# A change to a kernel

A Trainium2 kernel in Tile for eight cores. Each change is traced through the code before it is run; then its result is given, and at the end why.

## The inputs

From the reference program:

~~~python
D_MODEL = 1024
BATCH = 1
SEQ = 1024
DEPTH = 2
LRU_WIDTH = D_MODEL
LRU_HEADS = 8
LRU_HEAD_DIM = LRU_WIDTH // LRU_HEADS
LRU_CONV = 4
LRU_C = 8.0
SC_WIDTH = D_MODEL
SC_HEADS = 8
SC_CONV = 3
POOL_WIDTH = 2 * D_MODEL
POOL_WINDOWS = (2, 4, 8, 16)
POOL_GROUPS = len(POOL_WINDOWS)
POOL_GROUP_DIM = POOL_WIDTH // POOL_GROUPS
EVEN_IN = 2 * LRU_WIDTH + 4 * SC_WIDTH
EVEN_SPLITS = (LRU_WIDTH, 2 * LRU_WIDTH, 2 * LRU_WIDTH + SC_WIDTH,
               2 * LRU_WIDTH + 2 * SC_WIDTH, 2 * LRU_WIDTH + 3 * SC_WIDTH)
N_EVEN = (DEPTH + 1) // 2
N_ODD = DEPTH // 2
EPS = 1e-6
kernel_name = "hybrid_rglru_shortconv_pool_adaln"
_drawn_inputs = setup_float32
def setup_float32(seed: int = 0) -> dict:
    key = jax.random.key(0)
    ks = jax.random.split(key, 21)
    f32 = jnp.float32
    nrm = lambda k, shape, s: jax.random.normal(k, shape, f32) * s
    d = D_MODEL
    u = jax.random.uniform(ks[12], (N_EVEN, LRU_WIDTH), f32, minval=0.9, maxval=0.999)
    return {
        "x": nrm(ks[0], (BATCH, SEQ, d), 1.0),
        "c": nrm(ks[1], (BATCH, d), 1.0),
        "norm_g": 1.0 + nrm(ks[2], (DEPTH, d), 0.05),
        "mod_w": nrm(ks[3], (DEPTH, d, 3 * d), 0.5 * d ** -0.5),
        "mod_b": nrm(ks[4], (DEPTH, 3 * d), 0.02),
        "hy_w_in": nrm(ks[5], (N_EVEN, d, EVEN_IN), d ** -0.5),
        "hy_conv_w": nrm(ks[6], (N_EVEN, LRU_CONV, LRU_WIDTH), LRU_CONV ** -0.5),
        "hy_conv_b": nrm(ks[7], (N_EVEN, LRU_WIDTH), 0.02),
        "lru_w_a": nrm(ks[8], (N_EVEN, LRU_HEADS, LRU_HEAD_DIM, LRU_HEAD_DIM), LRU_HEAD_DIM ** -0.5),
        "lru_b_a": nrm(ks[9], (N_EVEN, LRU_WIDTH), 0.02),
        "lru_w_x": nrm(ks[10], (N_EVEN, LRU_HEADS, LRU_HEAD_DIM, LRU_HEAD_DIM), LRU_HEAD_DIM ** -0.5),
        "lru_b_x": nrm(ks[11], (N_EVEN, LRU_WIDTH), 0.02),
        "lru_lambda": jnp.log(u) - jnp.log1p(-u),
        "sc_conv_w": nrm(ks[13], (N_EVEN, SC_CONV, SC_WIDTH), SC_CONV ** -0.5),
        "hy_w_out": nrm(ks[14], (N_EVEN, LRU_WIDTH + SC_WIDTH, d), (LRU_WIDTH + SC_WIDTH) ** -0.5),
        "pool_w_in": nrm(ks[15], (N_ODD, d, 2 * POOL_WIDTH), d ** -0.5),
        "pool_w_grp": nrm(ks[16], (N_ODD, POOL_GROUPS, POOL_GROUP_DIM, POOL_GROUP_DIM), POOL_GROUP_DIM ** -0.5),
        "pool_b_grp": nrm(ks[17], (N_ODD, POOL_WIDTH), 0.02),
        "pool_scale": 1.0 + nrm(ks[18], (N_ODD, POOL_WIDTH), 0.1),
        "pool_w_out": nrm(ks[19], (N_ODD, POOL_WIDTH, d), POOL_WIDTH ** -0.5),
        "final_g": 1.0 + nrm(ks[20], (d,), 0.05),
    }
def setup_float32(seed=0):
    import zlib
    import numpy as np
    out = dict(_drawn_inputs(seed))
    spreads = {}
    factors = {'hy_conv_b': 7.742,
     'lru_b_a': 64.0,
     'lru_b_x': 44.723,
     'pool_b_grp': 8.0,
     'pool_scale': 2.941}
    for name, (base, spread) in spreads.items():
        noise = np.random.default_rng([zlib.crc32(name.encode()), seed]).standard_normal(out[name].shape)
        drawn = base * np.exp(spread * noise) if base else spread * noise
        out[name] = __import__('jax').numpy.asarray(drawn.astype(out[name].dtype))
    for name, factor in factors.items():
        out[name] = (out[name] * factor).astype(out[name].dtype)
    return out
def setup_inputs():
    return {k: jnp.asarray(v).astype(jnp.bfloat16) for k, v in setup_float32(0).items()}
~~~

## The kernel

This version passes the check below. Lines that stand in the diff are not repeated here, as marked.

~~~python
# ... lines 1 to 6 stand in the diff
F32 = mybir.dt.float32
# ... lines 8 to 13 stand in the diff
        "mod_b": (None, C8),
        "hy_conv_w": (None, None, C8),
        "hy_conv_b": (None, C8),
        "lru_w_a": (None, C8, None, None),
        "lru_b_a": (None, C8),
        "lru_w_x": (None, C8, None, None),
# ... lines 20 to 41 stand in the diff
    pid = nc.partition_id()
    x_in = ins["x"][0]
    with (
# ... lines 45 to 52 stand in the diff
        nc.vector.tensor_copy(id8[:], ident[0:8, 0:8])
        sel8 = sb.tile([8, 3, 128], F32, name="sel8")
        for i in range(3):
# ... lines 56 to 154 stand in the diff
            r = sb.tile([128, 1], F32, tag=tag + "r", bufs=2, name=tag + "r")
            nc.gpsimd.tensor_tensor(out=r[:], in0=ms[:], in1=mhalf[:], op=ALU.pow)
            return r
# ... lines 158 to 183 stand in the diff
        for i in range(3):
# ... lines 185 to 196 stand in the diff
        nc.gpsimd.memset(zp[:, 0:2], 0.0)
        xc = sb.tile([128, 1024], BF, tag="xc", name="xc")
        tr = sb.tile([128, 1024], F32, tag="A", name="tr")
        ti = sb.tile([128, 1024], F32, tag="B", name="ti")
        at = sb.tile([128, 1024], F32, tag="C", name="at")
# ... lines 202 to 264 stand in the diff
                inc = cc.remote_dma_broadcast_einops(yg[:], y[:], remote_sem=cc.sems[0], rearrange="R p (S f) -> S p R f")
# ... lines 266 to 301 stand in the diff
        x1 = sb.tile([128, 1024], F32, name="x1")
        sq1 = sb.tile([128, 2], F32, name="sq1")
        for n in range(2):
            nc.vector.tensor_tensor(out=x1[:, S(n)], in0=o0[n][:], in1=gate0[:, S(n)], op=ALU.mult)
            nc.vector.tensor_tensor(out=x1[:, S(n)], in0=x1[:, S(n)], in1=xo[:, S(n)], op=ALU.add)
# ... lines 307 to 391 stand in the diff
~~~

## The check

Each version is built for the chip and then run in the instruction-level simulator with its race detector on. The run must end, and the outputs must be finite and agree with the reference within bounds. A version can fail by a data race, a semaphore race, a deadlock, NaN or inf, wrong values, a read of memory that it has not written, or a refusal by the build. The simulator fills memory that was never written with NaN and refuses most reads of bytes that still belong to an earlier tile. Tile gives a tile its slot at its first write; tiles of one tag take their slots in the order in which the code first writes them, while other ready work may be reordered; a deadlock over slots is found when the kernel is built. The race detector takes semaphore waits and drains, with what follows from them, as order. Queue order serves between TensorE's matmuls and transposes, except in the row-tile case below; on another engine it does not order a compute instruction's write after an earlier compute instruction's read, whatever the distance. It also counts as data races, when nothing orders them, two engines on one PSUM bank and 32-partition quadrant, reads included; two matmuls from different row tiles of one tiling mode into one bank and quadrant; and two Pool instructions in which different Q7 cores both read or both write the same 16 partitions, the cores being counted from each operand's start partition. A wait on an engine's compute instruction covers its earlier compute instructions. Most reads of SBUF or PSUM bytes last written under another tensor's name are refused, padding included.

## Change 1, to the kernel above

~~~diff
--- before.py
+++ after.py
@@ -1,6 +1,11 @@
 import numpy as np
 from concourse import mybir, masks
 import concourse.bass as bass
+from concourse.libnrt import (
+    PhysicalAddress,
+    get_dma_mask_from_physical,
+    logical_to_physical_core_id,
+)
 AF = mybir.ActivationFunctionType
 ALU = mybir.AluOpType
 BF = mybir.dt.bfloat16
@@ -8,6 +13,8 @@
 G8 = [list(range(8))]
 C8 = ("core_a", "core_b", "hbm")
 WINDOWS = (2, 4, 8, 16)
+SYNC = mybir.DependencyInfo(mybir.DependencyClass.Sync, mybir.DependencyReason.DATA)
+NOSYNC = mybir.DependencyInfo(mybir.DependencyClass.NoSync, mybir.DependencyReason.DATA)
 def input_shard_spec():
     return {
         "mod_w": (None, None, C8),
@@ -20,22 +27,44 @@
         "lru_b_x": (None, C8),
         "lru_lambda": (None, C8),
         "sc_conv_w": (None, None, C8),
+        "pool_w_grp": (None, "hbm", None, None),
+        "pool_b_grp": (None, "hbm"),
+        "pool_scale": (None, "hbm"),
+        "pool_w_out": (None, "hbm", None),
     }
 def band_table():
-    t = np.zeros((8, 128, 4 * 128 + 4 * 16), np.float32)
+    t = np.zeros((8, 128, 640), np.float32)
     for r in range(8):
-        for k, w in enumerate(WINDOWS):
-            for i in range(128):
-                s = r * 128 + i
-                n = min(s + 1, w)
-                for q in range(s - n + 1, s + 1):
-                    j = q - r * 128
-                    if j >= 0:
-                        t[r, j, k * 128 + i] += 1.0 / n
-                    else:
-                        t[r, (r - 1) * 16 + 16 + j, 512 + k * 16 + i] += 1.0 / n
-                t[r, i, k * 128 + i] -= 1.0
+        half = r % 2
+        for s in range(2):
+            tile = r if s == 0 else r ^ 1
+            for g in range(2):
+                w = WINDOWS[2 * half + g]
+                for i in range(128):
+                    q1 = tile * 128 + i
+                    n = min(q1 + 1, w)
+                    for q in range(q1 - n + 1, q1 + 1):
+                        j = q - tile * 128
+                        sg = s * 2 + g
+                        if j >= 0:
+                            t[r, j, sg * 128 + i] += 1.0 / n
+                        elif tile % 2:
+                            t[r, 128 + j, 512 + sg * 16 + i] += 1.0 / n
+                        else:
+                            t[r, ((r - r % 2) - 2 + half) * 16 + 16 + j, 576 + sg * 16 + i] += 1.0 / n
+                    t[r, i, sg * 128 + i] -= 1.0
     return t
+def pair_arm(arm):
+    me = arm.pa.phys
+    pd = me ^ 1
+    return PhysicalAddress.from_phys(pd), get_dma_mask_from_physical(me, pd)
+def root_arm(arm):
+    rank = arm.logical % 8
+    me = logical_to_physical_core_id(arm.logical % 128, arm.node_id_4, trn_type="TRN2")
+    pd = logical_to_physical_core_id((arm.logical - rank) % 128, arm.node_id_4, trn_type="TRN2")
+    pa = arm.pa
+    dst = PhysicalAddress.from_phys(pa.phys - me + pd)
+    return rank, dst, (get_dma_mask_from_physical(me, pd) if rank else 0xFFFF)
 def kernel(tc, ins, outs):
     nc = tc.nc
     table = nc.inline_tensor(band_table(), name="band_table")
@@ -45,8 +74,81 @@
         tc.sbuf_pool(name="sb", bufs=1) as sb,
         tc.psum_pool(name="ps", bufs=1) as psp,
     ):
-        def ps(tag, shape, dt, bufs):
-            return psp.tile(shape, dt, tag=tag, bufs=bufs, name=tag)
+        def ps(tag, shape, dt=F32):
+            return psp.tile(shape, dt, tag=tag, bufs={"pj": 4, "gt": 2, "cc": 2}[tag], name=tag)
+        chain = []
+        def ld(out, in_, depth=3):
+            i = nc.sync.dma_start(out=out, in_=in_)
+            if len(chain) >= depth:
+                tc.add_manual_dep(i.ins, chain[-depth].name, SYNC, reason="bounded load queue")
+            chain.append(i.ins)
+            return i
+        vecA = sb.tile([32, 128], BF, name="vecA")
+        vecB = sb.tile([64, 128], BF, name="vecB")
+        nc.vector.memset(vecA[:], 0.0)
+        nc.vector.memset(vecB[:], 0.0)
+        rows = {}
+        def vrow(name, r0, ap, n, eng):
+            v = vecA if r0 < 32 else vecB
+            eng.dma_start(out=v[r0 % 32:r0 % 32 + n, :] if r0 < 32 else v[r0 - 32:r0 - 32 + n, :], in_=ap)
+            rows[name] = r0
+        vrow("c", 0, ins["c"].rearrange("o (k p) -> (o k) p", p=128), 8, nc.scalar)
+        vrow("lam", 8, ins["lru_lambda"][:, :], 1, nc.scalar)
+        mw0 = sb.tile([128, 8, 384], BF, tag="mw", name="mw0")
+        nc.sync.dma_start(out=mw0[:], in_=ins["mod_w"][0].rearrange("(k p) c -> p k c", p=128))
+        vrow("ng", 9, ins["norm_g"].rearrange("l (k p) -> (l k) p", p=128), 16, nc.scalar)
+        mb = sb.tile([1, 2, 384], BF, name="mb")
+        nc.scalar.dma_start(out=mb[:], in_=ins["mod_b"].rearrange("(o l) c -> o l c", o=1))
+        xt = sb.tile([128, 8, 1024], BF, tag="xt", name="xt")
+        xr = x_in.rearrange("(t p) d -> p t d", p=128)
+        nc.sync.dma_start(out=xt[:, 0:2], in_=xr[:, 0:2])
+        nc.sync.dma_start(out=xt[:, 2:4], in_=xr[:, 2:4])
+        win = sb.tile([128, 6, 8, 128], BF, tag="win", name="win")
+        wv = ins["hy_w_in"][0].rearrange("(k p) (j c) -> p j k c", p=128, j=6)
+        def ld_win(j):
+            nc.sync.dma_start(out=win[:, j], in_=wv[:, j, :, bass.ds(pid * 128, 128)])
+        ld_win(0)
+        vrow("cw", 32, ins["hy_conv_w"][0], 4, nc.sync)
+        vrow("cb", 36, ins["hy_conv_b"][:, :], 1, nc.sync)
+        vrow("ba", 37, ins["lru_b_a"][:, :], 1, nc.sync)
+        vrow("bx", 38, ins["lru_b_x"][:, :], 1, nc.sync)
+        vrow("sw", 39, ins["sc_conv_w"][0], 3, nc.sync)
+        ld_win(3)
+        wa = sb.tile([128, 2, 128], BF, name="wa")
+        nc.sync.dma_start(out=wa[:, 0], in_=ins["lru_w_a"][0, 0])
+        nc.sync.dma_start(out=wa[:, 1], in_=ins["lru_w_x"][0, 0])
+        nc.sync.dma_start(out=xt[:, 4:6], in_=xr[:, 4:6])
+        nc.sync.dma_start(out=xt[:, 6:8], in_=xr[:, 6:8])
+        for j in (4, 1, 5, 2):
+            ld_win(j)
+        vrow("bg", 42, ins["pool_b_grp"].rearrange("o (k p) -> (o k) p", p=128), 8, nc.sync)
+        vrow("scl", 50, ins["pool_scale"].rearrange("o (k p) -> (o k) p", p=128), 8, nc.sync)
+        m1v = ins["mod_w"][1].rearrange("(k p) c -> p k c", p=128)
+        xo = sb.tile([128, 1024], BF, name="xo")
+        ld(xo[:], x_in[bass.ds(pid * 128, 128), :])
+        wo0 = sb.tile([128, 16, 1024], BF, name="wo0")
+        w0v = ins["hy_w_out"][0].rearrange("(k p) c -> p k c", p=128)
+        for q in range(16):
+            ld(wo0[:, q], w0v[:, q])
+        band = sb.tile([128, 640], BF, name="band")
+        half = pid % 2
+        pw = sb.tile([128, 2, 8, 1024], BF, name="pw")
+        pwv = ins["pool_w_in"][0].rearrange("(k p) (m c) -> p m k c", p=128, m=2)
+        fg = sb.tile([128, 1024], BF, name="fg")
+        for m in range(2):
+            for k in range(8):
+                ld(pw[:, m, k], pwv[:, m, k, bass.ds(half * 1024, 1024)])
+        wgv = ins["pool_w_grp"][0].rearrange("g (k p) c -> p (g k) c", p=128)
+        w1v = ins["pool_w_out"][0].rearrange("(k p) c -> p k c", p=128)
+        def ld_wo1():
+            wg = sb.tile([128, 8, 512], BF, tag="win", name="wg")
+            for q in range(4):
+                ld(wg[:, 2 * q:2 * q + 2], wgv[:, 2 * q:2 * q + 2])
+            w = sb.tile([128, 8, 1024], BF, tag="hT", name="wo1")
+            for q in range(8):
+                ld(w[:, q], w1v[:, q])
+            ld(fg[:], ins["final_g"].rearrange("(o d) -> o d", o=1).to_broadcast([128, 1024]))
+            return wg, w
         ident = sb.tile([128, 128], BF, name="ident")
         masks.make_identity(nc, ident[:])
         id8 = sb.tile([8, 8], F32, name="id8")
@@ -56,99 +158,59 @@
             nc.vector.tensor_copy(sel8[:, i], ident[0:8, 5 + i:6 + i].to_broadcast([8, 128]))
         mhalf = sb.tile([128, 1], F32, name="mhalf")
         nc.vector.memset(mhalf[:], -0.5)
-        vec = sb.tile([96, 128], BF, name="vec")
-        nc.vector.memset(vec[:], 0.0)
-        rows = {}
-        nrow = 0
-        def vrow(name, ap, n, eng):
-            nonlocal nrow
-            eng.dma_start(out=vec[nrow:nrow + n, :], in_=ap)
-            rows[name] = nrow
-            nrow += n
-        vrow("c", ins["c"].rearrange("o (k p) -> (o k) p", p=128), 8, nc.scalar)
-        vrow("ng", ins["norm_g"].rearrange("l (k p) -> (l k) p", p=128), 16, nc.scalar)
-        vrow("cw", ins["hy_conv_w"][0], 4, nc.gpsimd)
-        vrow("cb", ins["hy_conv_b"][:, :], 1, nc.gpsimd)
-        vrow("ba", ins["lru_b_a"][:, :], 1, nc.gpsimd)
-        vrow("bx", ins["lru_b_x"][:, :], 1, nc.gpsimd)
-        vrow("lam", ins["lru_lambda"][:, :], 1, nc.gpsimd)
-        vrow("sw", ins["sc_conv_w"][0], 3, nc.gpsimd)
-        vrow("bg", ins["pool_b_grp"].rearrange("o (k p) -> (o k) p", p=128), 16, nc.gpsimd)
-        vrow("scl", ins["pool_scale"].rearrange("o (k p) -> (o k) p", p=128), 16, nc.gpsimd)
-        mb = sb.tile([1, 2, 384], BF, name="mb")
-        nc.gpsimd.dma_start(out=mb[:], in_=ins["mod_b"].rearrange("(o l) c -> o l c", o=1))
-        mw0 = sb.tile([128, 8, 384], BF, tag="mw", name="mw0")
-        nc.sync.dma_start(out=mw0[:], in_=ins["mod_w"][0].rearrange("(k p) c -> p k c", p=128))
-        xt = sb.tile([128, 8, 1024], BF, tag="xt", name="xt")
-        xr = x_in.rearrange("(t p) d -> p t d", p=128)
-        nc.sync.dma_start(out=xt[:, 0:2], in_=xr[:, 0:2])
-        nc.sync.dma_start(out=xt[:, 2:4], in_=xr[:, 2:4])
-        win = sb.tile([128, 6, 8, 128], BF, name="win")
-        pid_sp = pid
-        order = [0, 3, 4, 1, 5, 2]
-        wv = ins["hy_w_in"][0].rearrange("(k p) (j c) -> p j k c", p=128, j=6)
-        def ld_win(j):
-            nc.sync.dma_start(out=win[:, j], in_=wv[:, j, :, bass.ds(pid * 128, 128)])
-        ld_win(0)
-        wa = sb.tile([128, 2, 128], BF, name="wa")
-        nc.scalar.dma_start(out=wa[:, 0], in_=ins["lru_w_a"][0, 0])
-        nc.scalar.dma_start(out=wa[:, 1], in_=ins["lru_w_x"][0, 0])
-        for j in order[1:4]:
-            ld_win(j)
-        nc.sync.dma_start(out=xt[:, 4:8], in_=xr[:, 4:8])
-        for j in order[4:]:
-            ld_win(j)
-        xo = sb.tile([128, 1024], BF, name="xo")
-        nc.sync.dma_start(out=xo[:], in_=x_in[bass.ds(pid * 128, 128), :])
-        mw1 = sb.tile([128, 8, 384], BF, tag="mw", name="mw1")
-        nc.sync.dma_start(out=mw1[:], in_=ins["mod_w"][1].rearrange("(k p) c -> p k c", p=128))
-        band = sb.tile([128, 576], BF, name="band")
         nc.gpsimd.dma_start(out=band[:], in_=table[bass.ds(pid, 1), :, :].rearrange("o p c -> (o p) c"))
-        wo0 = sb.tile([128, 16, 1024], BF, tag="wo", name="wo0")
-        w0v = ins["hy_w_out"][0].rearrange("(k p) c -> p k c", p=128)
-        for q in range(4):
-            nc.sync.dma_start(out=wo0[:, 4 * q:4 * q + 4], in_=w0v[:, 4 * q:4 * q + 4])
-        pwv = ins["pool_w_in"][0].rearrange("(k p) c -> p k c", p=128)
-        pw = sb.tile([128, 8, 2048], BF, name="pw")
-        for q in range(4):
-            nc.sync.dma_start(out=pw[:, :, 512 * q:512 * q + 512], in_=pwv[:, :, 512 * q:512 * q + 512])
-        vps = ps("gt", [128, 96], BF, 2)
-        nc.tensor.transpose(vps[:], vec[:], ident[0:96, 0:96])
-        vt = sb.tile([128, 96], F32, name="vt")
-        nc.vector.tensor_copy(vt[:], vps[:])
+        vtA = sb.tile([128, 32], F32, name="vtA")
+        vtB = sb.tile([128, 64], F32, name="vtB")
         def col(name, k=0, n=1):
-            return vt[:, rows[name] + k:rows[name] + k + n]
+            r0 = rows[name] + k
+            return vtA[:, r0:r0 + n] if r0 < 32 else vtB[:, r0 - 32:r0 - 32 + n]
+        def vecs(v, vt, n):
+            p = ps("gt", [128, n], BF)
+            nc.tensor.transpose(p[:], v[:], ident[0:n, 0:n])
+            nc.vector.tensor_copy(vt[:], p[:])
+        vecs(vecA, vtA, 32)
+        spl = sb.tile([128, 1], F32, name="spl")
+        i_sp = nc.scalar.activation(spl[:], col("lam"), AF.Softplus, scale=-1.0)
         sct = sb.tile([128, 8], F32, name="sct")
-        nc.scalar.activation(sct[:], col("c", 0, 8), AF.Tanh, scale=0.5)
+        i_t = nc.scalar.activation(sct[:], col("c", 0, 8), AF.Tanh, scale=0.5)
+        tc.add_manual_dep(i_t.ins, i_sp.ins.name, NOSYNC, reason="table order")
         nc.vector.scalar_tensor_tensor(out=sct[:], in0=sct[:], scalar=1.0, in1=col("c", 0, 8), op0=ALU.add, op1=ALU.mult)
         sc = sb.tile([128, 8], BF, name="sc")
         nc.vector.tensor_scalar(out=sc[:], in0=sct[:], scalar1=0.5, scalar2=None, op0=ALU.mult)
+        sp4 = sb.tile([128, 4], F32, name="sp4")
+        for i, m in enumerate((-4.0, 4.0, -8.0)):
+            nc.gpsimd.tensor_scalar(out=sp4[:, i:i + 1], in0=spl[:], scalar1=m, scalar2=None, op0=ALU.mult)
+        n4, p4, n8 = sp4[:, 0:1], sp4[:, 1:2], sp4[:, 2:3]
         def modulation(l, mw):
-            mp = ps("gt", [1, 384], F32, 2)
+            mp = ps("gt", [1, 384])
             for k in range(8):
                 nc.tensor.matmul(mp[:], sc[:, k:k + 1], mw[:, k], start=k == 0, stop=k == 7)
             mine = sb.tile([1, 384], F32, name=f"mine{l}")
             nc.vector.tensor_tensor(out=mine[:], in0=mp[:], in1=mb[:, l], op=ALU.add)
-            mg = sb.tile([8, 384], F32, tag="mg", name=f"mg{l}")
+            mg = sb.tile([8, 384], F32, name=f"mg{l}")
             with tc.collective(replica_groups=G8, shared_outs=[mg[:]], sems=1) as cc:
                 inc = cc.remote_dma_broadcast_einops(mg[:], mine[:], remote_sem=cc.sems[0], repeat="R p f -> S (R p) f")
                 cc.wait_inc(cc.sems[0], inc, acquire=[mg[:]])
-            sp = ps("gt", [128, 3, 8], F32, 2)
+            sp = ps("gt", [128, 3, 8])
             for m in range(3):
                 nc.tensor.matmul(sp[:, m], mg[:, m * 128:(m + 1) * 128], id8[:], start=True, stop=True)
-            md = sb.tile([128, 8, 3], F32, tag="md", bufs=2, name=f"md{l}")
+            md = sb.tile([128, 8, 3], F32, name=f"md{l}")
             nc.vector.tensor_copy(md[:], sp[:].rearrange("p m r -> p r m"))
             mdf = md[:].rearrange("p r m -> p (r m)")
-            shift = mdf[:, 0:8]
             amp = sb.tile([128, 8], F32, name=f"amp{l}")
             nc.vector.scalar_tensor_tensor(out=amp[:], in0=mdf[:, 8:16], scalar=1.0, in1=col("ng", 8 * l, 8), op0=ALU.add, op1=ALU.mult)
-            gate = sb.tile([128, 1024], F32, tag=f"gate{l}", name=f"gate{l}")
+            return mdf[:, 0:8], amp, mg
+        def gate_rows(l, mg):
+            gate = sb.tile([128, 1024], F32, name=f"gate{l}")
             for i, (g0, c0, w) in enumerate(((0, 128, 256), (256, 0, 384), (640, 0, 384))):
-                gp = ps("gt", [128, 384], F32, 2)
+                gp = ps("gt", [128, 384])
                 nc.tensor.matmul(gp[:, 0:w], sel8[:, i], mg[:, c0:c0 + w], start=True, stop=True)
                 nc.scalar.copy(gate[:, g0:g0 + w], gp[:, 0:w])
-            return shift, amp, gate
-        shift0, amp0, gate0 = modulation(0, mw0)
+            return gate
+        shift0, amp0, mg0 = modulation(0, mw0)
+        mw1 = sb.tile([128, 8, 384], BF, tag="mw", name="mw1")
+        for q in range(2):
+            nc.scalar.dma_start(out=mw1[:, 4 * q:4 * q + 4], in_=m1v[:, 4 * q:4 * q + 4])
         def rstd_of(ss, tag):
             ms = sb.tile([128, 1], F32, tag=tag + "m", bufs=2, name=tag + "m")
             nc.gpsimd.tensor_scalar(out=ms[:], in0=ss, scalar1=1.0 / 1024, scalar2=1e-6, op0=ALU.mult, op1=ALU.add)
@@ -158,26 +220,29 @@
         hT = sb.tile([128, 8, 1024], BF, tag="hT", name="hT")
         junk = sb.tile([128, 1024], BF, name="junk")
         ss0 = sb.tile([128, 8], F32, name="ss0")
-        for t in range(8):
-            if t % 2 == 0:
-                nc.scalar.activation(junk[:], xt[:, t], AF.Square, accum_out=ss0[:, t:t + 1])
-            else:
-                nc.vector.scalar_tensor_tensor(out=junk[:], in0=xt[:, t], scalar=1.0, in1=xt[:, t], op0=ALU.mult, op1=ALU.mult, accum_out=ss0[:, t:t + 1])
-            r = rstd_of(ss0[:, t:t + 1], "s0")
-            xh = sb.tile([128, 1024], BF, tag="xh", bufs=3, name="xh")
-            nc.vector.tensor_scalar(out=xh[:], in0=xt[:, t], scalar1=r[:], scalar2=None, op0=ALU.mult)
-            tp = ps("pj", [128, 8, 128], BF, 3)
-            for k in range(8):
-                nc.tensor.transpose(tp[:, k], xh[:, k * 128:(k + 1) * 128], ident[:])
-            if t % 2 == 0:
-                nc.scalar.copy(hT[:, :, t * 128:(t + 1) * 128], tp[:])
-            else:
-                nc.vector.tensor_copy(hT[:, :, t * 128:(t + 1) * 128], tp[:])
-            if t % 4 == 3:
-                n = t // 4
-                for k in range(8):
-                    sl = hT[:, k, n * 512:(n + 1) * 512]
-                    nc.vector.tensor_scalar(out=sl, in0=sl, scalar1=amp0[:, k:k + 1], scalar2=shift0[:, k:k + 1], op0=ALU.mult, op1=ALU.add)
+        def S(n):
+            return slice(n * 512, (n + 1) * 512)
+        def norm_in(n):
+            xhs = []
+            for t in range(4 * n, 4 * n + 4):
+                if t % 2 == 0:
+                    nc.scalar.activation(junk[:], xt[:, t], AF.Square, accum_out=ss0[:, t:t + 1])
+                else:
+                    nc.vector.scalar_tensor_tensor(out=junk[:], in0=xt[:, t], scalar=1.0, in1=xt[:, t], op0=ALU.mult, op1=ALU.mult, accum_out=ss0[:, t:t + 1])
+                r = rstd_of(ss0[:, t:t + 1], "s0")
+                xh = sb.tile([128, 1024], BF, tag="xh", bufs=4, name="xh")
+                nc.vector.tensor_scalar(out=xh[:], in0=xt[:, t], scalar1=r[:], scalar2=None, op0=ALU.mult)
+                xhs.append(xh)
+            for k in range(8):
+                tp = ps("pj", [128, 512], BF)
+                for i in range(4):
+                    nc.tensor.transpose(tp[:, i * 128:(i + 1) * 128], xhs[i][:, k * 128:(k + 1) * 128], ident[:])
+                if k % 3 == 1:
+                    nc.scalar.activation(hT[:, k, S(n)], tp[:], AF.Identity, bias=shift0[:, k:k + 1], scale=amp0[:, k:k + 1])
+                else:
+                    nc.vector.tensor_scalar(out=hT[:, k, S(n)], in0=tp[:], scalar1=amp0[:, k:k + 1], scalar2=shift0[:, k:k + 1], op0=ALU.mult, op1=ALU.add)
+        norm_in(0)
+        vecs(vecB, vtB, 64)
         dg = sb.tile([128, 7, 128], BF, name="dg")
         for i in range(4):
             nc.gpsimd.tensor_scalar(out=dg[:, i], in0=ident[:], scalar1=col("cw", i), scalar2=None, op0=ALU.mult)
@@ -185,12 +250,6 @@
             nc.gpsimd.tensor_scalar(out=dg[:, 4 + i], in0=ident[:], scalar1=col("sw", i), scalar2=None, op0=ALU.mult)
         hb = sb.tile([128, 2], F32, name="hb")
         nc.gpsimd.tensor_scalar(out=hb[:], in0=col("ba", 0, 2), scalar1=0.5, scalar2=None, op0=ALU.mult)
-        spl = sb.tile([128, 1], F32, name="spl")
-        nc.scalar.activation(spl[:], col("lam"), AF.Softplus, scale=-1.0)
-        sp4 = sb.tile([128, 4], F32, name="sp4")
-        for i, m in enumerate((-4.0, 4.0, -8.0)):
-            nc.gpsimd.tensor_scalar(out=sp4[:, i:i + 1], in0=spl[:], scalar1=m, scalar2=None, op0=ALU.mult)
-        n4, p4, n8 = sp4[:, 0:1], sp4[:, 1:2], sp4[:, 2:3]
         xap = sb.tile([128, 1027], BF, name="xap")
         nc.gpsimd.memset(xap[:, 0:3], 0.0)
         zp = sb.tile([128, 1026], BF, name="zp")
@@ -202,63 +261,55 @@
         a2 = sb.tile([128, 1024], F32, tag="D", name="a2")
         th = sb.tile([128, 1024], F32, tag="E", name="th")
         sg = sb.tile([128, 1024], BF, name="sg")
-        tg = sb.tile([128, 1024], BF, tag="tg", name="tg")
-        gcs = sb.tile([128, 1024], BF, tag="gcs", name="gcs")
-        sgb = sb.tile([128, 1024], BF, name="sgb")
-        ya = sb.tile([128, 1024], BF, name="ya")
+        gcs = sb.tile([128, 1024], BF, name="gcs")
+        sgb = sb.tile([128, 1024], BF, tag="sgb", name="sgb")
+        ya = sb.tile([128, 1024], BF, tag="ya", name="ya")
         yb = sb.tile([128, 1024], BF, name="yb")
         cc2 = [None, None]
+        after_sqrt = []
         def proj(j, n):
-            p = ps("pj", [128, 512], F32, 3)
-            for k in range(8):
-                nc.tensor.matmul(p[:], win[:, j, k], hT[:, k, n * 512:(n + 1) * 512], start=k == 0, stop=k == 7)
+            p = ps("pj", [128, 512])
+            for k in range(8):
+                nc.tensor.matmul(p[:], win[:, j, k], hT[:, k, S(n)], start=k == 0, stop=k == 7)
             return p
-        def S(n):
-            return slice(n * 512, (n + 1) * 512)
         def xa_part(n):
             p = proj(0, n)
             nc.scalar.copy(xap[:, 3 + n * 512:3 + (n + 1) * 512], p[:])
         def lru_gates(n):
-            cv = ps("cv", [128, 512], F32, 1)
+            cv = ps("gt", [128, 512])
             for i in range(4):
                 nc.tensor.matmul(cv[:], dg[:, i], xap[:, i + n * 512:i + n * 512 + 512], start=i == 0, stop=i == 3)
             nc.vector.tensor_scalar(out=xc[:, S(n)], in0=cv[:], scalar1=col("cb"), scalar2=None, op0=ALU.add)
-            za = ps("gt", [128, 512], F32, 2)
+            za = ps("gt", [128, 512])
             nc.tensor.matmul(za[:], wa[:, 0], xc[:, S(n)], start=True, stop=True)
-            zx = ps("gt", [128, 512], F32, 2)
+            zx = ps("gt", [128, 512])
             nc.tensor.matmul(zx[:], wa[:, 1], xc[:, S(n)], start=True, stop=True)
             nc.scalar.activation(tr[:, S(n)], za[:], AF.Tanh, bias=hb[:, 0:1], scale=0.5)
             nc.scalar.activation(ti[:, S(n)], zx[:], AF.Tanh, bias=hb[:, 1:2], scale=0.5)
-            nc.scalar.activation(at[:, S(n)], tr[:, S(n)], AF.Exp, bias=n4, scale=n4)
             nc.scalar.activation(a2[:, S(n)], tr[:, S(n)], AF.Exp, bias=n8, scale=n8)
             nc.scalar.activation(th[:, S(n)], tr[:, S(n)], AF.Tanh, bias=p4, scale=p4)
+            i = nc.scalar.activation(at[:, S(n)], tr[:, S(n)], AF.Exp, bias=n4, scale=n4)
             nc.vector.scalar_tensor_tensor(out=th[:, S(n)], in0=a2[:, S(n)], scalar=1.0, in1=th[:, S(n)], op0=ALU.add, op1=ALU.mult)
             nc.vector.scalar_tensor_tensor(out=ti[:, S(n)], in0=ti[:, S(n)], scalar=1.0, in1=xc[:, S(n)], op0=ALU.add, op1=ALU.mult)
-        def ga_part(n):
-            p = proj(1, n)
-            nc.scalar.activation(tg[:, S(n)], p[:], AF.Tanh, scale=0.5)
-            nc.vector.scalar_tensor_tensor(out=sg[:, S(n)], in0=tg[:, S(n)], scalar=1.0, in1=p[:], op0=ALU.add, op1=ALU.mult)
-        def sc_part(n):
+            return i
+        def silu_of(p, dst, n):
+            i = nc.scalar.activation(dst[:, S(n)], p[:], AF.Silu)
+            tc.add_manual_dep(i.ins, after_sqrt[0].name, NOSYNC, reason="table order")
+        def sc_part1(n):
             p = proj(3, n)
             nc.scalar.copy(gcs[:, S(n)], p[:])
+        def sc_part2(n):
             p = proj(4, n)
             nc.vector.tensor_tensor(out=zp[:, 2 + n * 512:2 + (n + 1) * 512], in0=p[:], in1=gcs[:, S(n)], op=ALU.mult)
         def sc_conv(n):
-            cc2[n] = ps("cc", [128, 512], F32, 2)
+            cc2[n] = ps("cc", [128, 512])
             for i in range(3):
                 nc.tensor.matmul(cc2[n][:], dg[:, 4 + i], zp[:, i + n * 512:i + n * 512 + 512], start=i == 0, stop=i == 2)
         def sc_out(n):
-            p = proj(5, n)
-            nc.scalar.activation(sgb[:, S(n)], p[:], AF.Silu)
+            silu_of(proj(5, n), sgb, n)
             p = proj(2, n)
             nc.vector.tensor_tensor(out=sgb[:, S(n)], in0=p[:], in1=sgb[:, S(n)], op=ALU.mult)
             nc.vector.tensor_tensor(out=yb[:, S(n)], in0=cc2[n][:], in1=sgb[:, S(n)], op=ALU.mult)
-        def lru_scan():
-            nc.scalar.activation(th[:], th[:], AF.Sqrt, scale=1.0 / 16)
-            nc.vector.memset(th[:, 0:1], 0.25)
-            nc.vector.tensor_tensor(out=ti[:], in0=ti[:], in1=th[:], op=ALU.mult)
-            nc.vector.tensor_tensor_scan(out=a2[:], data0=at[:], data1=ti[:], initial=0.0, op0=ALU.mult, op1=ALU.add)
-            nc.vector.tensor_tensor(out=ya[:], in0=a2[:], in1=sg[:], op=ALU.mult)
         def alltoall(y, name):
             yg = sb.tile([128, 8, 128], BF, name=name)
             with tc.collective(replica_groups=G8, shared_outs=[yg[:]], sems=1) as cc:
@@ -266,36 +317,36 @@
                 cc.wait_inc(cc.sems[0], inc, acquire=[yg[:]])
             return yg
         xa_part(0)
-        sc_part(0)
+        sc_part1(0)
         lru_gates(0)
-        ga_part(0)
+        norm_in(1)
+        sc_part2(0)
+        xa_part(1)
         sc_conv(0)
-        xa_part(1)
-        sc_part(1)
+        sc_part1(1)
         lru_gates(1)
-        ga_part(1)
+        sc_part2(1)
+        i_sq = nc.scalar.activation(th[:], th[:], AF.Sqrt, scale=0.25)
+        after_sqrt.append(i_sq.ins)
+        nc.vector.memset(th[:, 0:1], 0.5)
+        nc.vector.tensor_tensor(out=ti[:], in0=ti[:], in1=th[:], op=ALU.mult)
+        nc.vector.tensor_tensor_scan(out=a2[:], data0=at[:], data1=ti[:], initial=0.0, op0=ALU.mult, op1=ALU.add)
+        silu_of(proj(1, 0), sg, 0)
+        silu_of(proj(1, 1), sg, 1)
+        nc.vector.tensor_tensor(out=ya[:], in0=a2[:], in1=sg[:], op=ALU.mult)
         sc_conv(1)
-        lru_scan()
         yag = alltoall(ya, "yag")
         sc_out(0)
         sc_out(1)
+        gate0 = gate_rows(0, mg0)
         ybg = alltoall(yb, "ybg")
-        shift1, amp1, gate1 = modulation(1, mw1)
-        pwg = []
-        for h in range(2):
-            g = sb.tile([128, 8, 1024], BF, tag=("xt", "hT")[h], name=f"pwg{h}")
-            for q in range(2):
-                c0 = 2048 + h * 1024 + q * 512
-                nc.sync.dma_start(out=g[:, :, 512 * q:512 * q + 512], in_=pwv[:, :, c0:c0 + 512])
-            pwg.append(g)
-        wg = sb.tile([128, 16, 512], BF, tag="wg", name="wg")
-        nc.sync.dma_start(out=wg[:], in_=ins["pool_w_grp"][0].rearrange("g (k p) c -> p (g k) c", p=128))
-        fgr = sb.tile([1, 1024], BF, tag="tg", name="fgr")
-        nc.gpsimd.dma_start(out=fgr[:], in_=ins["final_g"].rearrange("(o d) -> o d", o=1))
-        o0 = [ps("pj", [128, 512], F32, 3) for _ in range(2)]
+        wg, wo1 = ld_wo1()
+        o0 = [ps("pj", [128, 512]) for _ in range(2)]
         for k in range(8):
             for n in range(2):
                 nc.tensor.matmul(o0[n][:], yag[:, k], wo0[:, k, S(n)], start=k == 0, stop=False)
+        shift1, amp1, mg1 = modulation(1, mw1)
+        gate1 = gate_rows(1, mg1)
         for n in range(2):
             for k in range(8):
                 nc.tensor.matmul(o0[n][:], ybg[:, k], wo0[:, 8 + k, S(n)], start=False, stop=k == 7)
@@ -307,85 +358,108 @@
             nc.scalar.activation(junk[:, S(n)], x1[:, S(n)], AF.Square, accum_out=sq1[:, n:n + 1])
         nc.vector.tensor_tensor(out=sq1[:, 0:1], in0=sq1[:, 0:1], in1=sq1[:, 1:2], op=ALU.add)
         r1 = rstd_of(sq1[:, 0:1], "s1")
-        xh1 = sb.tile([128, 1024], BF, tag="xh", bufs=3, name="xh1")
+        xh1 = sb.tile([128, 1024], BF, tag="xh", bufs=4, name="xh1")
         nc.vector.tensor_scalar(out=xh1[:], in0=x1[:], scalar1=r1[:], scalar2=None, op0=ALU.mult)
-        wo1 = sb.tile([128, 16, 1024], BF, tag="wo", name="wo1")
-        w1v = ins["pool_w_out"][0].rearrange("(k p) c -> p k c", p=128)
-        for q in range(4):
-            nc.sync.dma_start(out=wo1[:, 4 * q:4 * q + 4], in_=w1v[:, 4 * q:4 * q + 4])
-        h1T = sb.tile([128, 8, 128], BF, tag="xc", name="h1T")
-        tp = ps("cv", [128, 8, 128], BF, 1)
-        for k in range(8):
-            nc.tensor.transpose(tp[:, k], xh1[:, k * 128:(k + 1) * 128], ident[:])
-        for k in range(8):
-            if k % 2 == 0:
-                nc.vector.tensor_scalar(out=h1T[:, k], in0=tp[:, k], scalar1=amp1[:, k:k + 1], scalar2=shift1[:, k:k + 1], op0=ALU.mult, op1=ALU.add)
-            else:
-                nc.scalar.activation(h1T[:, k], tp[:, k], AF.Identity, bias=shift1[:, k:k + 1], scale=amp1[:, k:k + 1])
-        vs = sb.tile([128, 2048], BF, tag="A", name="vs")
-        for b in range(4):
-            p = ps("pj", [128, 512], F32, 3)
-            for k in range(8):
-                nc.tensor.matmul(p[:], h1T[:, k], pw[:, k, b * 512:(b + 1) * 512], start=k == 0, stop=k == 7)
-            if b % 2 == 0:
-                nc.scalar.copy(vs[:, b * 512:(b + 1) * 512], p[:])
-            else:
-                nc.vector.tensor_copy(vs[:, b * 512:(b + 1) * 512], p[:])
-        vh = sb.tile([128, 2048], BF, tag="B", name="vh")
-        with tc.collective(replica_groups=G8, shared_outs=[vh[:]], sems=1) as cc:
-            inc = cc.remote_dma_broadcast_einops(vh[:], vs[112:128], remote_sem=cc.sems[0], repeat="R p f -> S (R p) f")
-            cc.wait_inc(cc.sems[0], inc, acquire=[vh[:]])
-        sg1 = sb.tile([128, 16, 128], BF, tag="C", name="sg1")
-        for b in range(4):
-            p = ps("pj", [128, 4, 128], F32, 3)
-            for i in range(4):
+        h1 = [sb.tile([128, 8, 128], BF, name=f"h1{s}") for s in range(2)]
+        vs = sb.tile([128, 2, 1024], BF, tag="B", name="vs")
+        vh = sb.tile([128, 2, 1024], BF, tag="D", name="vh")
+        part = sb.tile([128, 2, 512], BF, tag="ya", name="part")
+        rec = sb.tile([128, 2, 512], BF, tag="sgb", name="rec")
+        of = sb.tile([128, 2, 512], BF, tag="xc", name="of")
+        og = sb.tile([128, 2, 8, 512], BF, tag="xt", name="og")
+        with tc.collective(
+            replica_groups=G8,
+            shared_outs=[h1[1][:], vh[:], rec[:], og[:]],
+            sems=6,
+        ) as cc:
+            def to_partner(dst, src, k):
+                for arm in tc.SwitchCoreId([mybir.EngineType.Pool], n=128):
+                    pa, mask = pair_arm(arm)
+                    cc.remote_dma(dst, src, remote_sem=cc.sems[k], pid=pa.pnc, routing_id=pa.rid, dma_engine_mask=mask)
+                cc.wait_inc(cc.sems[k], 16, acquire=[dst])
+            tp = ps("gt", [128, 8, 128], BF)
+            for k in range(8):
+                nc.tensor.transpose(tp[:, k], xh1[:, k * 128:(k + 1) * 128], ident[:])
+            for k in range(8):
+                if k % 2 == 0:
+                    nc.vector.tensor_scalar(out=h1[0][:, k], in0=tp[:, k], scalar1=amp1[:, k:k + 1], scalar2=shift1[:, k:k + 1], op0=ALU.mult, op1=ALU.add)
+                else:
+                    nc.scalar.activation(h1[0][:, k], tp[:, k], AF.Identity, bias=shift1[:, k:k + 1], scale=amp1[:, k:k + 1])
+            to_partner(h1[1][:], h1[0][:], 0)
+            sg1 = sb.tile([128, 8, 2, 128], BF, tag="C", name="sg1")
+            for s in range(2):
+                for b in range(2):
+                    p = ps("pj", [128, 512])
+                    for k in range(8):
+                        nc.tensor.matmul(p[:], h1[s][:, k], pw[:, 0, k, S(b)], start=k == 0, stop=k == 7)
+                    if b == 0:
+                        nc.scalar.copy(vs[:, s, S(b)], p[:])
+                    else:
+                        nc.vector.tensor_copy(vs[:, s, S(b)], p[:])
+                if s == 1:
+                    inc = cc.remote_dma_broadcast_einops(vh[:].rearrange("p s f -> p (s f)"), vs[112:128].rearrange("p s f -> p (s f)"), remote_sem=cc.sems[1], repeat="R p f -> S (R p) f")
+                    cc.wait_inc(cc.sems[1], inc, acquire=[vh[:]])
+                for b in range(2):
+                    p = ps("pj", [128, 4, 128])
+                    for i in range(4):
+                        t = b * 4 + i
+                        for k in range(8):
+                            nc.tensor.matmul(p[:, i], pw[:, 1, k, t * 128:(t + 1) * 128], h1[s][:, k], start=k == 0, stop=k == 7)
+                    nc.scalar.activation(sg1[:, b * 4:b * 4 + 4, s], p[:], AF.Silu)
+                    for i in range(4):
+                        t = b * 4 + i
+                        nc.gpsimd.tensor_scalar(out=sg1[:, t, s], in0=sg1[:, t, s], scalar1=col("scl", t), scalar2=None, op0=ALU.mult)
+            dT = sb.tile([128, 8, 2, 128], BF, tag="E", name="dT")
+            for b in range(2):
+                for s in range(2):
+                    sg_ = s * 2 + b
+                    p = ps("gt", [128, 4, 128])
+                    for i in range(4):
+                        t = b * 4 + i
+                        c = slice(t * 128, (t + 1) * 128)
+                        nc.tensor.matmul(p[:, i], vs[:, s, c], band[:, sg_ * 128:(sg_ + 1) * 128], start=True, stop=False)
+                        nc.tensor.matmul(p[:, i, 0:16], vs[:, 1 - s, c], band[:, 512 + sg_ * 16:512 + (sg_ + 1) * 16], start=False, stop=False)
+                        nc.tensor.matmul(p[:, i, 0:16], vh[:, 1 - s, c], band[:, 576 + sg_ * 16:576 + (sg_ + 1) * 16], start=False, stop=True)
+                    if s == 0:
+                        nc.scalar.copy(dT[:, b * 4:b * 4 + 4, s], p[:])
+                    else:
+                        nc.vector.tensor_copy(dT[:, b * 4:b * 4 + 4, s], p[:])
+            y1 = sb.tile([128, 8, 2, 128], BF, name="y1")
+            for b in range(2):
+                for i2 in range(2):
+                    p = ps("pj", [128, 2, 256])
+                    for i in range(2):
+                        t = b * 4 + i2 * 2 + i
+                        d0 = (i2 * 2 + i) * 128
+                        for k in range(4):
+                            nc.tensor.matmul(p[:, i], wg[:, b * 4 + k, d0:d0 + 128], dT[:, b * 4 + k].rearrange("p s f -> p (s f)"), start=k == 0, stop=k == 3)
+                        nc.vector.scalar_tensor_tensor(out=y1[:, t].rearrange("p s f -> p (s f)"), in0=p[:, i], scalar=col("bg", t), in1=sg1[:, t].rearrange("p s f -> p (s f)"), op0=ALU.add, op1=ALU.mult)
+            for n in range(2):
+                p = ps("cc", [128, 512])
                 for k in range(8):
-                    c0 = (b % 2 * 4 + i) * 128
-                    nc.tensor.matmul(p[:, i], pwg[b // 2][:, k, c0:c0 + 128], h1T[:, k], start=k == 0, stop=k == 7)
-            nc.scalar.activation(sg1[:, b * 4:b * 4 + 4], p[:], AF.Silu)
-            for i in range(4):
-                t = b * 4 + i
-                nc.vector.tensor_scalar(out=sg1[:, t], in0=sg1[:, t], scalar1=col("scl", t), scalar2=None, op0=ALU.mult)
-        dT = sb.tile([128, 16, 128], BF, tag="D", name="dT")
-        for b in range(4):
-            p = ps("gt", [128, 4, 128], F32, 2)
-            for i in range(4):
-                t = b * 4 + i
-                nc.tensor.matmul(p[:, i], vs[:, t * 128:(t + 1) * 128], band[:, b * 128:(b + 1) * 128], start=True, stop=False)
-                nc.tensor.matmul(p[:, i, 0:16], vh[:, t * 128:(t + 1) * 128], band[:, 512 + b * 16:512 + (b + 1) * 16], start=False, stop=True)
-            if b % 2 == 0:
-                nc.scalar.copy(dT[:, b * 4:b * 4 + 4], p[:])
-            else:
-                nc.vector.tensor_copy(dT[:, b * 4:b * 4 + 4], p[:])
-        y1 = sb.tile([128, 16, 128], BF, tag="E", name="y1")
-        for b in range(4):
-            p = ps("pj", [128, 4, 128], F32, 3)
-            for i in range(4):
-                t = b * 4 + i
-                for k in range(4):
-                    nc.tensor.matmul(p[:, i], wg[:, b * 4 + k, i * 128:(i + 1) * 128], dT[:, b * 4 + k], start=k == 0, stop=k == 3)
-                nc.vector.scalar_tensor_tensor(out=y1[:, t], in0=p[:, i], scalar=col("bg", t), in1=sg1[:, t], op0=ALU.add, op1=ALU.mult)
-        o1 = [ps("cc", [128, 512], F32, 2) for _ in range(2)]
-        for k in range(8):
+                    nc.tensor.matmul(p[:], y1[:, k, 1], wo1[:, k, S(n)], start=k == 0, stop=k == 7)
+                nc.scalar.copy(part[:, n, 0:256], p[:, 0:256])
+                nc.vector.tensor_copy(part[:, n, 256:512], p[:, 256:512])
+                to_partner(rec[:, n], part[:, n], 2 + n)
+            x2 = sb.tile([128, 1024], F32, tag="A", name="x2")
+            sq2 = sb.tile([128, 2], F32, name="sq2")
             for n in range(2):
-                nc.tensor.matmul(o1[n][:], y1[:, k], wo1[:, k, S(n)], start=k == 0, stop=False)
+                p = ps("pj", [128, 512])
+                for k in range(8):
+                    nc.tensor.matmul(p[:], y1[:, k, 0], wo1[:, k, S(n)], start=k == 0, stop=False)
+                nc.tensor.matmul(p[:], ident[:], rec[:, n], start=False, stop=True)
+                nc.vector.tensor_tensor(out=x2[:, S(n)], in0=p[:], in1=gate1[:, S(n)], op=ALU.mult)
+                nc.vector.tensor_tensor(out=x2[:, S(n)], in0=x2[:, S(n)], in1=x1[:, S(n)], op=ALU.add)
+                nc.scalar.activation(junk[:, S(n)], x2[:, S(n)], AF.Square, accum_out=sq2[:, n:n + 1])
+            nc.vector.tensor_tensor(out=sq2[:, 0:1], in0=sq2[:, 0:1], in1=sq2[:, 1:2], op=ALU.add)
+            r2 = rstd_of(sq2[:, 0:1], "s2")
+            for n in range(2):
+                nc.vector.scalar_tensor_tensor(out=of[:, n], in0=x2[:, S(n)], scalar=r2[:], in1=fg[:, S(n)], op0=ALU.mult, op1=ALU.mult)
+                for arm in tc.SwitchCoreId([mybir.EngineType.Pool], n=256):
+                    rank, pa, mask = root_arm(arm)
+                    cc.remote_dma(og[:, n, rank], of[:, n], remote_sem=cc.sems[4 + n], pid=pa.pnc, routing_id=pa.rid, dma_engine_mask=mask)
+                    if rank == 0:
+                        cc.wait_inc(cc.sems[4 + n], 4 * 16 + 4 * 8, acquire=[og[:, n]])
+        ov = outs[0][0].rearrange("(r p) d -> p r d", p=128)
         for n in range(2):
-            for k in range(8, 16):
-                nc.tensor.matmul(o1[n][:], y1[:, k], wo1[:, k, S(n)], start=False, stop=k == 15)
-        fg = sb.tile([128, 1024], BF, tag="gcs", name="fg")
-        nc.gpsimd.partition_broadcast(fg[:], fgr[:])
-        x2 = sb.tile([128, 1024], F32, tag="gate0", name="x2")
-        sq2 = sb.tile([128, 2], F32, name="sq2")
-        for n in range(2):
-            nc.vector.tensor_tensor(out=x2[:, S(n)], in0=o1[n][:], in1=gate1[:, S(n)], op=ALU.mult)
-            nc.vector.tensor_tensor(out=x2[:, S(n)], in0=x2[:, S(n)], in1=x1[:, S(n)], op=ALU.add)
-            nc.scalar.activation(junk[:, S(n)], x2[:, S(n)], AF.Square, accum_out=sq2[:, n:n + 1])
-        nc.vector.tensor_tensor(out=sq2[:, 0:1], in0=sq2[:, 0:1], in1=sq2[:, 1:2], op=ALU.add)
-        r2 = rstd_of(sq2[:, 0:1], "s2")
-        of = sb.tile([128, 1024], BF, tag="xh", bufs=3, name="of")
-        nc.vector.scalar_tensor_tensor(out=of[:], in0=x2[:], scalar=r2[:], in1=fg[:], op0=ALU.mult, op1=ALU.mult)
-        og = sb.tile([128, 8, 1024], BF, tag="wg", name="og")
-        with tc.collective(replica_groups=G8, shared_outs=[og[:]], sems=1) as cc:
-            inc = cc.remote_dma_broadcast_einops(og[:], of[:], remote_sem=cc.sems[0], repeat="R p f -> S p R f")
-            cc.wait_inc(cc.sems[0], inc, acquire=[og[:]])
-        nc.sync.dma_start(out=outs[0][0].rearrange("(r p) d -> p r d", p=128), in_=og[:])
+            nc.sync.dma_start(out=ov[:, :, S(n)], in_=og[:, n])
~~~

### Trace

1. The diff, hunk by hunk.
   - Imports and `SYNC`/`NOSYNC`: names for the helpers.
   - `input_shard_spec`: four pool weights split on "hbm".
   - `band_table`: (8, 128, 640).
   - `pair_arm`, `root_arm`: physical destinations and DMA masks.
   - Loads: `vecA`/`vecB`, bounded `ld` chain, new `band`, `pw`, `fg`, `ld_wo1` (tags win, hT).
   - PSUM tags become pj 4, gt 2, cc 2.
   - `modulation` split from `gate_rows`; `mw1` on the scalar queue.
   - `norm_in` fuses amp and shift into the evacuation, with xh at 4 buffers.
   - Gates: Silu replaces tanh, Sqrt scale 0.25, seed 0.5.
   - The tail: one collective with 6 semaphores, pair exchange, partial sums, gather into `og` (tag xt), output DMA per half.

2. Are the vector rows all in range? `vecA` holds c 0-7, lam 8 and ng 9-24; `vecB` holds 32-57 less 32: cw 0-3, cb 4, ba 5, bx 6, sw 7-9, bg 10-17, scl 18-25. The hb slice `col("ba", 0, 2)` takes ba and bx. The memsets fill the rest, so the transposes meet no unwritten bytes.

3. Space. The large tiles are xt 16384, win 12288, wo0 32768, pw 32768, hT 16384, mw 6144, tags A-E 20480, xh 8192, two gates 8192, x1, h1 and y1 4096 each, eleven 2048-byte tiles (xo, fg, junk, xc, sg, gcs, sgb, ya, yb, yag, ybg) 22528, xap and zp 4160 padded, dg 1792, band 1280, mine and mg 6144, mb and sel8 3072, ident, vecA, vecB, wa and id8 1312. With about 1.3 KiB of small tiles the total is near 207,500 bytes. The Trainium skill's SBUF page gives about 208 KiB, 212,992 bytes, usable. About 5.4 KiB remains. PSUM is 4 + 2 + 2 = 8 banks, and the largest tile (`[128, 8, 128]` bf16) is 2048 bytes.

4. Can a slot wait for itself? In `lru_gates`, cv, za and zx use two gt slots. zx needs cv released, and cv is released by the xc write that za already needs. In `norm_in(0)` four xh tiles are live together with four slots; t=4 waits for the k=7 transposes, which need only earlier work. `wg` waits for the last `proj(2, 1)`, and `wo1` for the last hT read; neither depends on later SP loads. `mw1` on the scalar queue waits for modulation 0's matmuls, which need only earlier work. The two proj(1) tiles hold pj until Sqrt, whose inputs come from earlier pj users. o0 holds two of four pj slots while modulation 1 uses gt. No cycle is visible.

5. Is the LRU scaling preserved? The old value was sqrt(u/16) = 0.25·sqrt(u) times 2·silu; the new one is 0.5·sqrt(u) times silu. The seed moves 0.25 to 0.5 likewise. Equal. `after_sqrt` is filled before the first `silu_of` call, so index 0 exists.

6. Convolution windows: for n=0, xap columns 0-514 are read, with 0-2 zeroed and 3-514 written by `xa_part(0)`. zp for n=0 reads 0-513, all written by the memset and `sc_part2(0)`. For n=1 `xa_part(1)` and `sc_part2(1)` precede.

7. Does the new band pick the right halo? For r=2, half 0, s=0, tile 2: row (2-2+0)·16+16+j, that is core 0, read from `vh[:, 1 - s]` = its s=1, tile 1. For r=3, half 1, s=1, tile 2: (2-2+1)·16+16+j, core 1, `vh[:, 0]` = its own tile 1. For odd tile 3 on core 3, s=0: row 128+j of `vs[:, 1]`, tile 2. Tile 0 produces no negative j, since n = min(q1+1, w). For r=7 the even tile 6 uses core 5, within 128 rows. Unused columns are zero.

8. Accumulation in dT: `p[:, i]` starts over 128 columns, then two 16-column matmuls add, then i+1 starts. The Trainium skill says a first matmul clears the bank's bits and leaves its data, so finished groups survive. The same holds for the gate tiles and the `[128, 2, 256]` tiles, whose groups are sequential.

9. Pair exchange. `to_partner(h1[1][:], h1[0][:], 0)` uses semaphore 0, the halves of rec use 2 and 3, and vh uses 1; none is shared. Each has one sender. The wait of 16 requires the pair mask to post 16, and the helper's body is not printed. part, vs and h1 are not overwritten after sending. y1's s=1 half is the partner's tile, so part plus rec forms the full sum through `nc.tensor.matmul(p[:], ident[:], rec[:, n], ...)`. bf16 rounding of part is mild.

10. The gather: `cc.remote_dma(og[:, n, rank], of[:, n], ...)` goes to `root_arm`'s destination, the physical core of `arm.logical - rank`, so rank 0 only. At rank 0, eight writers fill `og[:, n, 0..7]`, and the wait is 4·16 + 4·8 = 96. Whether four masks post 16 and four post 8 rests on the unprinted mask helper.

11. Who writes og on ranks 1 to 7? The destination is rank 0 in every arm, and `if rank == 0: cc.wait_inc(...)` gives the acquire only there. The old broadcast sent to all eight with "R p f -> S p R f". Now nothing lands in og on the other seven cores.

12. Does anything read og there? The last lines, `for n in range(2): nc.sync.dma_start(out=ov[:, :, S(n)], in_=og[:, n])`, stand outside the switch and carry no rank condition. Core 1 therefore reads 2 × 8 × 512 bf16 per partition from a tile that it never received. og has tag xt, so those 16384 bytes were last written by the four xt loads, under xt's name. That matches the stated refusal of bytes last written under another tensor's name. Listing og in `shared_outs` offers it to remote writers; no printed line writes it. Whether entry into the collective marks the bytes as written is not shown.

13. The remaining places: `fg` is loaded by a broadcast source, which a DMA may repeat. The Pool scaling of sg1 touches SBUF only. x2 takes tag A after tr's last read. None of these fails.

14. Weighing. The computation traces correctly up to the gather, and rank 0's output looks right if the masks post 96. The output DMA on ranks 1 to 7 reads og without a writer, on every schedule, and its bytes still carry xt's data. The forecast is a refused read at the output store; the reservation is that shared outputs may be treated as written, or that only rank 0's store is judged.

Verdict before the run: it reads memory that it has not written, or goes out of bounds (chance of passing: 40 in 100).

### Result

The version read memory that it had not written, or went out of bounds.

~~~text
concourse.bass_interp.WorkerFailure: Worker process crashed during simulation: 2 (exit code 1)
Worker 2 raised RuntimeError: Attempt to read data for sbuf tensor og_713 (id: 97) accessed memory that's potentially conflicting with
- xt_118 (line 102, id: 10)
~~~

## Trying a fix

Steps 11 and 12 found this fault: worker 2 is one of ranks 1 to 7, og_713 is the `og` of the output store, and xt_118 is the earlier tile of its tag. Every core stores the whole output, so every core's `og` must receive all eight rows of each half.

~~~diff
--- before.py
+++ after.py
@@ -456,9 +456,6 @@
             for n in range(2):
                 nc.vector.scalar_tensor_tensor(out=of[:, n], in0=x2[:, S(n)], scalar=r2[:], in1=fg[:, S(n)], op0=ALU.mult, op1=ALU.mult)
-                for arm in tc.SwitchCoreId([mybir.EngineType.Pool], n=256):
-                    rank, pa, mask = root_arm(arm)
-                    cc.remote_dma(og[:, n, rank], of[:, n], remote_sem=cc.sems[4 + n], pid=pa.pnc, routing_id=pa.rid, dma_engine_mask=mask)
-                    if rank == 0:
-                        cc.wait_inc(cc.sems[4 + n], 4 * 16 + 4 * 8, acquire=[og[:, n]])
+                inc = cc.remote_dma_broadcast_einops(og[:, n], of[:, n], remote_sem=cc.sems[4 + n], repeat="R p f -> S p R f")
+                cc.wait_inc(cc.sems[4 + n], inc, acquire=[og[:, n]])
         ov = outs[0][0].rearrange("(r p) d -> p r d", p=128)
         for n in range(2):
~~~

Each push now fills `og[:, n]` on all eight cores, and each core's store waits for the count that the helper returns, 16 from eight senders. Semaphores 4 and 5 stay separate and no space is added. The new risk is the helper's handling of a sliced destination. The failing store waited for no arithmetic, so it may also have hidden a fault in the pair exchange or the tail. A pass is still more likely than not. Chance of passing: 77 in 100.

The patched version passed the check.

The run confirms that filling `og` on all eight cores closes the refused read; the patched version was not run on a chip. The patch cures the fault but gives up the gather to rank 0, leaving `root_arm` unused. "must receive all eight rows" is too strong: a store on rank 0 only was untried. "waited for no arithmetic" is false: after the join the read waits for 96, padded on ranks 1 to 7.

## Why change 1 failed

The deciding rule is the check's: most reads of SBUF or PSUM bytes last written under another tensor's name are refused, the output store's among them, and a place in `shared_outs` does not make bytes written. From the tools, `cc.wait_inc` as called here executes nothing, and the join pads the other arms, so no hang comes first. A chip would copy the stale bytes by an ordinary DMA. Before the change a broadcast filled `og` on all eight cores.

The trace in hindsight. Steps 11 and 12 decided it. Step 9 has two false statements. One is "Each has one sender.": `vh` on semaphore 1 is a push from eight cores, 2 each, 16 in all; the pair transfers alone have one sender. The other is "part plus rec forms the full sum": `part` is this core's share of the partner's tile and is sent away, and the full sum is the core's own product over `y1[:, k, 0]` in PSUM plus `rec`. The other numbers recount, among them 96, 16384 and the space sum near 207,500. The result settles step 12's doubt: the collective does not mark shared outputs as written. It settles step 14's second reservation as well: the refusal came from worker 2, one of ranks 1 to 7, so what the store reads is judged on cores other than rank 0 too. The mask counts in steps 9 and 10 rested on helper code that is not printed, and the patched version no longer uses those of step 10.

To carry over. When a broadcast becomes a gather to one core, check on every other core whether the receive buffer is still read and who wrote its bytes under that name, above all when it takes a reused tag.
